# A change to a kernel

A Trainium2 kernel in raw Bass. Each change is traced through the code before it is run; then its result is given, and at the end why.

## The inputs

From the reference program:

~~~python
D_MODEL = 1024
BATCH = 1
SEQ = 256
DEPTH = 2
CTX_LEN = 256
GRID_W = 64
W_FOURIER = D_MODEL // 2
N_FOURIER_GROUPS = 4
W_SSM = D_MODEL // 2
SSM_GROUP = 16
N_SSM_GROUPS = W_SSM // SSM_GROUP
SSM_STATE = 64
DT_MIN = 1e-3
DT_MAX = 1e-1
D_FF = ((8 * D_MODEL // 3 + 255) // 256) * 256
N_EXPERTS = 8
TOP_K = 2
D_FF_EXPERT = 7 * D_MODEL // 2
N_DENSE = (DEPTH + 1) // 2
N_MOE = DEPTH // 2
OFF_SSM = W_FOURIER
OFF_GA = W_FOURIER + W_SSM
OFF_GB = OFF_GA + D_MODEL
IN_COLS = OFF_GB + D_MODEL
EPS = 1e-6
POS_BASE = 10000.0
kernel_name = 'fourier_s5_gated_moe_diffusion_block'
~~~

The reference program's inputs, by name, type and shape:

~~~text
x: float32 [1, 256, 1024]
c: float32 [1, 1024]
ctx: float32 [1, 256, 1024]
c_ctx: float32 [1024]
w_mod: float32 [2, 1024, 6144]
b_mod: float32 [2, 6144]
norm1_g: float32 [2, 1024]
norm2_g: float32 [2, 1024]
w_in: float32 [2, 1024, 3072]
w_four: float32 [2, 512, 1024]
ssm_a_re: float32 [2, 2, 32, 64]
ssm_a_im: float32 [2, 2, 32, 64]
ssm_log_dt: float32 [2, 2, 32]
ssm_b_re: float32 [2, 2, 32, 64, 16]
ssm_b_im: float32 [2, 2, 32, 64, 16]
ssm_c_re: float32 [2, 2, 32, 16, 64]
ssm_c_im: float32 [2, 2, 32, 16, 64]
ssm_d: float32 [2, 512]
w_glu_a: float32 [2, 512, 1024]
w_glu_b: float32 [2, 512, 1024]
w_out: float32 [2, 1024, 1024]
ffn_w_gate: float32 [1, 1024, 2816]
ffn_w_up: float32 [1, 1024, 2816]
ffn_w_down: float32 [1, 2816, 1024]
moe_w_router: float32 [1, 1024, 8]
moe_b_router: float32 [1, 8]
moe_w_gate: float32 [1, 8, 1024, 3584]
moe_w_up: float32 [1, 8, 1024, 3584]
moe_w_down: float32 [1, 8, 3584, 1024]
final_g: float32 [1024]
~~~

## The kernel

This version passes the check below. Parts that the changes do not touch are left out, as marked.

~~~python
from contextlib import ExitStack
import numpy as np
import concourse.bass as bass
from concourse import mybir
F32 = mybir.dt.float32
F32R = mybir.dt.float32r
I32 = mybir.dt.int32
U32 = mybir.dt.uint32
ALU = mybir.AluOpType
ACT = mybir.ActivationFunctionType
AX = mybir.AxisListType
P = 128
D = 1024
KD = D // P
CTX = 256
SEQ = 256
NT = CTX + SEQ
DEPTH = 2
WF = 512
MB = WF // P
CHUNK = 8
NCH = NT // CHUNK
ST = 64
SG = 16
# ... lines 25 to 31 left out
RING = 3
MRING = 3
SLOT = 4096
PLACES = KD // 2 * (SEQ // 64 + 64)
NLAG = 2 * CHUNK - 1
GW = NLAG * SG
ADA_TILES = 12 * DEPTH
# ... lines 39 to 44 stand in the diff
C_TRI, C_IOTA, C_CS, C_CN, C_SN = 282, 410, 666, 922, 1434
C_N = 1946
def constants():
# ... lines 48 to 52 left out
    c[:, C_E16:C_E16 + SG] = (p[:, None] % SG) == np.arange(SG)[None, :]
# ... lines 54 to 66 left out
def positions():
# ... lines 68 to 74 left out
    rows, cols = e[:, 0:KD // 2, ::64].reshape(P, -1), e[:, KD // 2:KD, 0:64].reshape(P, -1)
    return np.concatenate([rows, cols], axis=1)
def program(nc, a, out, bps, cks, gds, uds, yds):
    top = ExitStack()
    with top:
        def sem(name):
            return top.enter_context(nc.semaphore(name))
        def sb(stack, name, shape, dt=F32):
            return stack.enter_context(nc.sbuf_tensor(name, shape, dt))
# ... lines 84 to 121 left out
        bw_stored = [sem(f"bw_stored{i}") for i in range(2)]
        c_made = sem("c_made")
        b_masked = sem("b_masked")
        cw_stored = [sem(f"cw_stored{i}") for i in range(2)]
        lags_done = sem("lags_done")
        g_made = sem("g_made")
        g_stored = sem("g_stored")
        u_stored = sem("u_stored")
        pack_in = sem("pack_in")
        toep_in = sem("toep_in")
        y_stored = [sem(f"y_stored{i}") for i in range(2)]
# ... lines 133 to 156 left out
        def dense(keys, banks):
            for n, key in enumerate(keys):
                b = banks[n % len(banks)]
# ... lines 160 to 168 stand in the diff
                    lag_at[key] = ITS * key[1] + 4 * key[2] + 3
                else:
                    side_order.append(key)
        def blocks_of(l, names):
            return [(n, l, m) for n in names for m in range(4 if n in ("u", "f") else 8)]
        dense([("ss", 0, 0), ("inv", 0, 0)] + blocks_of(0, ("u", "ga", "f", "gb", "ya", "glub", "glua", "out")) + [("ss", 0, 1), ("inv", 0, 1)], (0, 1))
# ... lines 175 to 184 stand in the diff
            for m in range(part * PARTS[0], part * PARTS[0] + size):
                ffn_keys += [("gate", 0, m), ("up", 0, m)]
# ... lines 187 to 189 left out
        dense(blocks_of(1, ("u", "f", "ga", "gb", "ya", "glub", "glua")), (0, 1, 2, 3))
        side([("dft1", 1, m, t) for m in range(4) for t in range(2, 4)])
        side([("E", 1, m, d) for m in range(4) for d in range(2)])
        side([("dft2", 1, m, 1) for m in range(4)])
        side([("Y", 1, mh, c) for mh in range(2) for c in range(2)])
# ... lines 195 to 198 left out
        def place(key):
            b, n = bank_of[key]
            if key in dense_at:
                return ps[:, b, :], dense_done, bank_free[b], dense_at[key], n
            if key in lag_at:
                return ps[:, b, :], lags_done, bank_free[b], lag_at[key], n
            return ps[:, b, :], side_done, bank_free[b], side_at[key], n
        def bank_for(pe, key):
            bank, _, free, _, n = place(key)
# ... lines 208 to 210 left out
        def arrived(eng, key):
            bank, done, free, i, _ = place(key)
            eng.wait_ge(done, i + 1)
            return bank, free
        def taken(eng, key):
            _, _, free, _, n = place(key)
# ... lines 217 to 231 left out
        for i, key in enumerate(ffn_tiles):
# ... lines 233 to 277 left out
        early = ExitStack()
# ... lines 279 to 282 left out
        mid = ExitStack()
        mix = ExitStack()
        zt = sb(mix, "zt", [P, CHUNK, 2, 32])
        lam1 = sb(mix, "lam1", [P, 2, 2 * 32])
# ... lines 287 to 297 stand in the diff
        mixed = ExitStack()
        Gh = sb(mixed, "Gh", [P, KD, SEQ], F32R)
        mixed.close()
        BP0 = sb(mix, "BP0", [P, 2, 4, P])
        BWs = sb(mix, "BWs", [P, 4, 2, P])
        mixed_low = ExitStack()
        Gl = sb(mixed_low, "Gl", [P, KD, NT], F32R)
        mixed_low.close()
        G = sb(mix, "G", [P, KD, NT])
# ... lines 307 to 310 left out
        GR = sb(mix, "GR", [P, 2 * SLOT])
        G2 = GR[:, 0:SLOT].rearrange("p (k t) -> p k t", k=KD)
        R3 = GR[:, SLOT:2 * SLOT]
        Q = R3.rearrange("p (a m c) -> p a m c", a=4, m=4)
        par = ExitStack()
        zi = sb(par, "zi", [P, 2, 2 * 32])
        ldt = sb(par, "ldt", [P, 2 * 32])
        zs = sb(par, "zs", [P, 14, 2 * 32])
        zint = sb(par, "zint", [P, 2 * 32], I32)
# ... lines 320 to 326 stand in the diff
        turns.close()
        out_high2 = ExitStack()
# ... lines 329 to 344 stand in the diff
        hid = sb(ffn_whole, "hid", [P, max(PARTS), NT])
        ffn_whole.close()
        ffn = ExitStack()
# ... lines 348 to 351 left out
        ffn.close()
        mid.close()
# ... lines 354 to 375 left out
        S = sb(moe, "S", [P, 2, 2 * P], F32R)
# ... lines 377 to 456 left out
        def _(sp):
            sp.dma_start(silu_c[:], a["cT"]).then_inc(cond_in, 16)
            sp.dma_start(con[:, 0:C_FIRST], a["con"][:, 0:C_FIRST]).then_inc(con_in, 16)
            def ring_load(key):
                n = stream_at[key]
                if n == 1:
                    for t, name in ((bmod, "bmod"), (gains, "gains")):
                        sp.dma_start(t[:], a[name]).then_inc(vectors_in, 16)
                if n == RING:
                    for i, key_ in enumerate((("mod", 0, 3), ("w_in", 0, 1))):
                        sp.dma_start(GR[:, SLOT * i:SLOT * i + SLOT], tile_src(key_)).then_inc(ahead_in[i], 16)
                    sp.dma_start(raw[:].rearrange("p a r c h -> p (a r c h)"), a["bc"][0]).then_inc(raw_in, 16)
                    sp.dma_start(con[:, C_FIRST:C_N], a["con"][:, C_FIRST:C_N]).then_inc(inputs_in, 16)
                    for t, name in ((dskip, "dskip"), (wrt, "wrt"), (brt, "brt")):
# ... lines 471 to 477 stand in the diff
                if n >= RING:
                    before = stream[n - RING]
                    if before[0] == "mod":
                        sp.wait_ge(mod_rows_done, before[2] + 1)
                    else:
                        _, done, _, at, _ = place(last_use[before])
                        sp.wait_ge(done, at + 1)
                src = tile_src(key)
                sp.dma_start(ring[n % RING][:, 0:src.shape[-1]], src).then_inc(landed[n % RING], 16)
            def pack_load(l):
                sp.wait_ge(u_stored, 16 * 4 * (l + 1))
# ... lines 489 to 492 left out
            def toep_load(l):
                sp.wait_ge(g_stored, 16 * 2 * (l + 1))
                for m in range(4):
                    _, done, _, at, _ = place(("dft2", l, m, 1))
                    sp.wait_ge(done, at + 1)
# ... lines 498 to 501 left out
            def ys_move(l, mh):
# ... lines 503 to 507 left out
                for j in range(CHUNK):
                    sp.dma_start(dv.rearrange("m (g p) (j c) -> j p (m g) c", p=SG, j=CHUNK)[j],
                                 yv[SG * j:SG * j + SG]).then_inc(y_stored[mh], 16)
                sp.wait_ge(y_stored[mh], 16 * CHUNK * (l + 1))
                sp.dma_start(pack[:, 2 * mh:2 * mh + 2, 0:CHUNK * n], dv.rearrange("m p c -> p m c")).then_inc(ys_in, 16)
# ... lines 513 to 525 left out
            def begin(pas):
                if pas:
                    sp.wait_ge(low_done, NE * 2 * TILES)
                for t in range(MRING):
                    load(t, 0, NE * pas)
            def expert(e, pas):
                x = e + NE * pas
                for t in range(MRING, TILES + MRING):
                    if pas == 0 and e == NE - 1 and t >= TILES:
                        continue
                    sp.wait_ge(low_done, x * (2 * TILES) + 2 * (t - MRING) + 2)
# ... lines 537 to 542 left out
            sp.wait_ge(dense_done, dense_at[("out", DEPTH - 1, 7)] + 1)
            begin(0)
            sp.wait_ge(count_ready, 1)
# ... lines 546 to 548 left out
            with sp.If(most > P):
# ... lines 550 to 552 left out
                sp.wait_ge(mlanded[MRING - 1], 16 * (2 * NE * TILES // MRING + 1))
            for q in range(4):
                sp.wait_ge(out_ready, 2 * q + 2)
                sp.dma_start(out[:, 2 * q:2 * q + 2, :], fin[:, 2 * q:2 * q + 2, :]).then_inc(out_stored, 16)
            sp.wait_ge(out_stored, 16 * 4)
        @block.scalar
        def _(act):
# ... lines 560 to 576 left out
            def mod_rows(t):
                if t % 4 < 3:
                    return
                act.wait_ge(mod_rows_done, t + 1)
                if t >= 4:
# ... lines 582 to 609 stand in the diff
                    nc.scalar.activation(dst.rearrange("p (g r c) -> p r g c", g=4, r=2)[:, r],
                                         bank.rearrange("p (g c) -> p g c", g=4), ACT.Copy).then_inc(free, 1)
                if l == 1:
# ... lines 613 to 633 stand in the diff
                taken(act, key)
                act.dma_start(uds[l, m], stage[:, m, :]).then_inc(u_stored, 16)
            def stage_y(l, mh):
                n = NCH - HALF_C * l
# ... lines 638 to 644 stand in the diff
                    dst = stage[:].rearrange("p m t -> p (m t)")[:, 16 * n * mh:16 * n * mh + 16 * n]
                    nc.scalar.activation(dst.rearrange("p (g c n) -> p c g n", c=2, n=n)[:, c],
# ... lines 647 to 650 left out
            def root(k, l, n):
                bank, free = arrived(act, (k, l, n))
                rows = slice(ST if (l, n) == (1, 1) else 0, P)
                nc.scalar.activation(rms[rows, 0:P], bank[rows, 0:P], ACT.Sqrt, scale=1.0 / D,
                                     bias=epst[rows, 0:1]).then_inc(free, 1)
            def evac(key, dst, func=ACT.Copy, cols=NT):
                bank, free = arrived(act, key)
                nc.scalar.activation(dst, bank[:, 0:cols], func).then_inc(free, 1)
            def weights_high(i):
                if i >= 2:
                    _, done, _, at, _ = place(last_use[split_tiles[i - 2]])
                    act.wait_ge(done, at + 1)
# ... lines 663 to 688 left out
            for l in range(DEPTH):
                t0 = CTX * l
                n = NT - t0
# ... lines 692 to 696 left out
                for m in range(4):
                    stage_u(l, m)
# ... lines 699 to 752 stand in the diff
                        masked(1, m - 4)
                        store_reads(1, m - 4)
                    evac(("glub", l, m), aT[:, m, t0:NT], ACT.Sigmoid, n)
# ... lines 756 to 767 left out
                if l == 1:
                    for m in range(8):
                        act.wait_ge(mix_ready, 8 + m + 1)
                        nc.scalar.activation(Gh[:, m, :], G[:, m, CTX:NT], ACT.Copy).then_inc(mixed_high, 1)
# ... lines 772 to 811 left out
            def take_high(pas, i, what, dst, par=0):
                b, _, u = misc_use(pas, i, what, par)
                act.wait_ge(misc_done, u + 1)
                nc.scalar.activation(dst, ps[:, 6 + b, :], ACT.Copy).then_inc(misc_high, 1)
            def take_weights(pas, i, par, to):
                b, _, u = misc_use(pas, i, ("W", 0), par)
# ... lines 818 to 875 left out
        def _(dve):
# ... lines 877 to 935 left out
            def poles():
                link(V.tensor_scalar(w, n, 0.25, BIG, ALU.mult, ALU.add))
                link(V.tensor_scalar(w, w, BIG, None, ALU.subtract))
                link(V.scalar_tensor_tensor(n, w, -4.0, n, ALU.mult, ALU.add))
                link(V.tensor_tensor(w, n, n, ALU.mult))
                link(V.tensor_scalar(qb, w, 4.0, None, ALU.is_equal))
                link(V.tensor_scalar(qa, n, 0.0, None, ALU.is_equal))
                link(V.tensor_tensor(qa, qa, qb, ALU.subtract))
                link(V.tensor_scalar(qb, n, 1.0, None, ALU.is_equal))
                link(V.tensor_scalar(w, n, -1.0, None, ALU.is_equal))
                link(V.tensor_tensor(qb, qb, w, ALU.subtract))
                er = z[6]
                lr, li = lam1[:, 0, :], lam1[:, 1, :]
                link(V.tensor_tensor(w, qa, c, ALU.mult))
                link(V.tensor_tensor(z[12], qb, s, ALU.mult))
                link(V.tensor_tensor(w, w, z[12], ALU.subtract))
                link(V.tensor_tensor(lr, w, er, ALU.mult))
                link(V.tensor_tensor(w, qa, s, ALU.mult))
                link(V.tensor_tensor(z[12], qb, c, ALU.mult))
                link(V.tensor_tensor(w, w, z[12], ALU.add))
                link(V.tensor_tensor(li, w, er, ALU.mult))
                l1, d1, d2 = z[12], z[1], z[2]
                link(V.tensor_scalar(l1, lr, 1.0, None, ALU.subtract))
                link(V.tensor_tensor(d1, are, are, ALU.mult))
                link(V.tensor_tensor(d2, aim, aim, ALU.mult))
                link(V.tensor_tensor(d1, d1, d2, ALU.add))
                link(V.reciprocal(d1, d1))
                link(V.tensor_tensor(z[3], l1, are, ALU.mult))
                link(V.tensor_tensor(z[7], li, aim, ALU.mult))
                link(V.tensor_tensor(z[3], z[3], z[7], ALU.add))
                link(V.tensor_tensor(wv[:, 0, :], z[3], d1, ALU.mult))
                link(V.tensor_tensor(z[3], li, are, ALU.mult))
                link(V.tensor_tensor(z[7], l1, aim, ALU.mult))
                link(V.tensor_tensor(z[3], z[3], z[7], ALU.subtract))
                link(V.tensor_tensor(wv[:, 1, :], z[3], d1, ALU.mult))
            def power(k0, k1, by):
# ... lines 972 to 978 left out
                V.tensor_tensor(x3, A_r, b_i, ALU.mult)
# ... lines 980 to 996 stand in the diff
                wr, wi = (wv[:, r, 32 * l:32 * l + 32].unsqueeze(2).to_broadcast([P, 32, SG]) for r in range(2))
                br, bi = raw[:, 0, 0], raw[:, 0, 1]
                V.tensor_tensor(x1, wr, br, ALU.mult)
                V.tensor_tensor(x2, wi, bi, ALU.mult)
                V.tensor_tensor(x3, wr, bi, ALU.mult)
                link(V.tensor_tensor(x4, wi, br, ALU.mult))
                V.tensor_tensor(br, x1, x2, ALU.subtract)
                V.tensor_tensor(bi, x3, x4, ALU.add).then_inc(bbar_ready, 1)
                dve.wait_ge(bbar_ready, l + 1)
            def spread(l, n, which, dst, ks):
# ... lines 1007 to 1013 left out
                v_r, v_i = (raw[:, which, r, c0:c0 + 4, :].unsqueeze(2).to_broadcast([P, 4, cnt_, SG]) for r in range(2))
                x1, x2 = (v[:, 0:4 * cnt_ * SG].rearrange("p (g k h) -> p g k h", g=4, h=SG) for v in (tmp, rms))
# ... lines 1016 to 1020 left out
                if which == 0:
# ... lines 1022 to 1028 stand in the diff
                        _, done, _, at, _ = place(("turn", l, n - back, r))
                        dve.wait_ge(done, at + 1)
                v = BPs[b][:].rearrange("p r g (j h) -> p r g j h", h=SG)
                j0 = 0 if d else CHUNK - 1
                for r in range(2):
                    V.tensor_copy(v[:, r, :, j0, :], raw[:, 0, r, c0:c0 + 4, :])
                js = slice(1, CHUNK) if d else slice(0, CHUNK - 1)
                ks = list(range(1, CHUNK)) if d else list(range(CHUNK - 1, 0, -1))
                spread(l, n, 0, [v[:, r, :, js, :] for r in range(2)], ks).then_inc(powers_made, 1)
                dve.wait_ge(powers_made, ITS * l + n + 1)
            def out_powers(l, n):
                d, b = n % 2, n % 2
                c0 = 8 * (n // 2) + 4 * d
                if n == 0:
                    if l == 0:
                        dve.wait_ge(u_stored, 16 * 4)
# ... lines 1045 to 1057 stand in the diff
                v = CWs[b][:].rearrange("p r g (k h) -> p r g k h", h=SG)
                q0 = 0 if d else CHUNK
                V.tensor_copy(v[:, 0, :, q0, :], raw[:, 1, 0, c0:c0 + 4, :])
                V.tensor_scalar(v[:, 1, :, q0, :], raw[:, 1, 1, c0:c0 + 4, :], -1.0, None, ALU.mult)
                qs = slice(1, CHUNK + 1) if d else slice(0, CHUNK)
                ks = list(range(1, CHUNK + 1)) if d else list(range(CHUNK, 0, -1))
                spread(l, n, 1, [v[:, r, :, qs, :] for r in range(2)], ks).then_inc(c_made, 1)
# ... lines 1065 to 1073 stand in the diff
                o = SG * (CHUNK - 1)
                for m in range(2):
                    last = V.scalar_tensor_tensor(Gs[:, m, o:o + SG], con[:, C_E16:C_E16 + SG],
                                                  dskip[:, l, 2 * mh + m:2 * mh + m + 1], Gs[:, m, o:o + SG],
                                                  ALU.mult, ALU.add)
                last.then_inc(g_made, 1)
            def mod_columns(n_):
                lo, hi = (MOD_BATCH[n_ - 1] if n_ else 0), MOD_BATCH[n_]
                dve.wait_ge(mod_cols_done, hi // 4)
                V.tensor_tensor(modf[:, 4 * lo:4 * hi, :],
                                ps[:, 3, 8 * lo:8 * hi].rearrange("p (a c) -> p a c", c=2),
                                bmodf[:, 4 * lo:4 * hi].unsqueeze(2).to_broadcast([P, 4 * (hi - lo), 2]),
                                ALU.add).then_inc(mod_cols_taken, 1)
                dve.wait_ge(mod_cols_taken, n_ + 1)
# ... lines 1088 to 1094 left out
            def invert(l, n_):
                taken(dve, ("ss", l, n_))
                rows = slice(ST if (l, n_) == (1, 1) else 0, P)
                V.reciprocal(rms[rows, 0:P], rms[rows, 0:P]).then_inc(inv_ready, 1)
# ... lines 1099 to 1123 left out
            def weights_low(i):
                s_, w_ = stream_at[split_tiles[i]] % RING, tile_src(split_tiles[i]).shape[-1]
# ... lines 1126 to 1128 left out
            def out_weights_low(i):
                s_ = stream_at[out_tiles[i]] % RING
# ... lines 1131 to 1137 left out
            def residual(key, l, m, gate, lo, squares=True):
                bank, free = arrived(dve, key)
                for s_ in range(lo // CTX, 2):
                    v = hT[:, m, 256 * s_:256 * s_ + 256]
                    last = V.scalar_tensor_tensor(v, bank[:, 256 * s_ - lo:256 * s_ - lo + 256],
                                                  modv[:, l, gate + m, s_:s_ + 1], v, ALU.mult, ALU.add)
# ... lines 1144 to 1148 left out
            for l in range(DEPTH):
                t0 = CTX * l
# ... lines 1151 to 1162 stand in the diff
                    for k in range(ITS):
                        in_powers(0, k)
# ... lines 1165 to 1176 left out
                with dve.Fori(0, NCH // UN) as i:
                    for u in range(UN):
# ... lines 1179 to 1182 left out
                        V.tensor_tensor(sc1[:], now, l8r, ALU.mult).then_inc(scan_step, 1)
                        V.tensor_tensor(sc2[:, ::-1, :], now, l8x, ALU.mult).then_inc(scan_step, 1)
                        dve.wait_ge(scan_step, sb0 + i * (4 * UN) + 4 * u + 1)
                        V.tensor_tensor(sc1[:], sc1[:], nxt, ALU.add).then_inc(scan_step, 1)
                        dve.wait_ge(scan_step, sb0 + i * (4 * UN) + 4 * u + 3)
                        V.tensor_tensor(nxt, sc1[:], sc2[:], ALU.add).then_inc(scan_step, 1)
                    dve.wait_ge(scan_step, sb0 + i * (4 * UN) + 4 * UN)
                scans[0] = sb0 + 4 * NCH
                if l == 0:
# ... lines 1192 to 1204 stand in the diff
                if l == 0:
                    for k in range(4):
                        out_powers(1, k)
                for m in range(8):
                    taken(dve, ("glub", l, m))
                    taken(dve, ("gb", l, m))
                    bank, free = arrived(dve, ("glua", l, m))
                    V.tensor_tensor(aT[:, m, t0:NT], aT[:, m, t0:NT], bank[:, 0:n_], ALU.mult).then_inc(free, 1)
# ... lines 1213 to 1215 left out
                    V.tensor_tensor(G[:, m, t0:NT], G[:, m, t0:NT], G2[:, m, t0:NT], ALU.add).then_inc(mix_ready, 1)
# ... lines 1217 to 1237 left out
                if l == 0:
                    for b in range(2):
                        dve.wait_ge(cw_stored[b], 16 * ITS)
                    dve.wait_ge(g_stored, 16 * 4)
# ... lines 1242 to 1317 left out
            def take_low(pas, i, what, high, low, par=0):
                b, _, u = misc_use(pas, i, what, par)
                dve.wait_ge(misc_high, high_use(pas, i, what, par))
                V.tensor_tensor(low, ps[:, 6 + b, :], high.bitcast(F32), ALU.subtract).then_inc(misc_taken[b], 1)
            def scatter(pas, i, j, par=0):
                b, _, u = misc_use(pas, i, ("S", j), par)
# ... lines 1324 to 1405 left out
        def _(pe):
            mm = nc.tensor.matmul
            def mod_sums(t):
                if t == 3:
                    pe.wait_ge(ahead_in[0], 16)
                    wv = GR[:, 0:SLOT].rearrange("p (k c) -> p k c", k=KD)
                else:
                    n = stream_at[("mod", 0, t)]
                    pe.wait_ge(landed[n % RING], 16 * (n // RING + 1))
                    wv = ring[n % RING][:].rearrange("p (k c) -> p k c", k=KD)
                if t and t % 4 == 0:
                    pe.wait_ge(mod_rows_taken, t // 4)
                for k in range(KD):
                    g = 32 * (k % 4)
                    last = mm(ps[g:g + 8, 2, :], silu4[:, k, t % 4, :], wv[:, k, :],
                              start=(t % 4 == 0 and k < 4), stop=(t % 4 == 3 and k >= 4), skip_group_check=True)
                last.then_inc(mod_rows_done, 1)
            def mod_turn(t):
                if t % 4 < 3:
                    return
                pe.wait_ge(mod_rows_taken, t // 4 + 1)
                if t - 3 in MOD_BATCH:
                    pe.wait_ge(mod_cols_taken, MOD_BATCH.index(t - 3) + 1)
                cols = ps[:, 3, 8 * t - 24:8 * t + 8].rearrange("p (t q c) -> p q t c", t=4, q=4)
                for q in range(4):
                    last = mm(cols[:, q], mrow[:, P * q:P * q + P],
# ... lines 1432 to 1438 stand in the diff
                    for g in range(4):
                        last = nc.tensor.transpose(bank[:, P * g:P * g + P], BPs[b][:, r, g, :], ident)
                    last.then_inc(side_done, 1)
            def lags(l, n):
                b = n % 2
                mh, q = n // 4, n % 4
                pe.wait_ge(c_made, ITS * l + n + 1)
                pe.wait_ge(b_masked, 2 * (ITS * l + n + 1))
                bank = bank_for(pe, ("lag", l, mh)) if q == 0 else place(("lag", l, mh))[0]
                o = GW * (q // 2) + (SG * (CHUNK - 1) if q % 2 else 0)
                s_ = 0 if q % 2 else SG
# ... lines 1450 to 1456 stand in the diff
            pe.wait_ge(mod_bank_zero, 1)
            def slot(key):
# ... lines 1459 to 1461 left out
            def product(key, pairs, cols=NT, blocks=None):
# ... lines 1463 to 1467 left out
                last.then_inc(place(key)[1], 1)
            def split_product(key, wh, wl, xh, xl, n, blocks, tile):
# ... lines 1470 to 1481 left out
                last.then_inc(place(key)[1], 1)
# ... lines 1483 to 1491 left out
            def inverse_rows(l, n):
                g0 = 2 if (l, n) == (1, 1) else 0
                rows = slice(32 * g0, P)
# ... lines 1495 to 1508 left out
            def split_outputs():
                banks = [bank_for(pe, ("out", 1, m)) for m in range(8)]
# ... lines 1511 to 1530 left out
            def split_inputs():
                for name, i in (("u", len(ffn_tiles)), ("f", len(ffn_tiles) + 1)):
                    t0 = CTX if name == "f" else 0
# ... lines 1534 to 1536 left out
                    banks = [bank_for(pe, (name, 1, m)) for m in range(4)]
# ... lines 1538 to 1565 left out
            for l in range(DEPTH):
                t0 = CTX * l
# ... lines 1568 to 1576 left out
                for m in range(4 if l == 0 else 0):
                    product(("u", l, m), [(w[:, k, P * m:P * m + P], aT[:, k, :]) for k in range(KD)],
                            blocks=(a_ready, 0) if m == 0 else None)
                    if l == 0 and m == 1:
                        mod_sums(4)
                def gate_a(k):
# ... lines 1583 to 1609 stand in the diff
                if l == 0:
                    for n in (ITS - 2, ITS - 1):
                        for r in range(2):
                            taken(pe, ("turn", 0, n, r))
                for m in range(4):
# ... lines 1615 to 1617 left out
                    for d in range(2):
                        bank = bank_for(pe, ("E", l, m, d))
                        for g in range(4):
                            for r in range(2):
                                o = (2 * g + r) * NCH
                                for c in range(2):
                                    rows = slice(ST * c, ST * c + ST)
                                    u_ = pack4[:, m, 2 * g + c, :]
                                    o_ = bank[rows, o:o + NCH]
                                    if d:
                                        u_ = u_.rearrange("p (s c) -> p s c", s=2)[:, :, ::-1]
                                        o_ = o_.rearrange("p (s c) -> p s c", s=2)
# ... lines 1630 to 1640 stand in the diff
                    first_transform()
                for m in range(4):
                    for s in range(l, 2):
                        pairs = []
                        for k in range(2):
                            t = 2 * s + k
                            taken(pe, ("dft1", l, m, t))
# ... lines 1648 to 1653 stand in the diff
                    pe.wait_ge(a_copied, KD)
                for name, tile in ((("gb", 4),) if l == 0 else (("ga", 2), ("gb", 4))):
                    for h in range(2):
                        w = slot(("w_in", l, tile + h))[:].rearrange("p (k c) -> p k c", k=KD)
# ... lines 1658 to 1672 stand in the diff
                    banks = [bank_for(pe, ("Y", l, mh, c)) for c in range(2)]
                    if mh == 0:
                        pe.wait_ge(scan_step, 4 * NCH * (l + 1))
                    for i in range(8):
                        m, g = 2 * mh + i // 4, i % 4
                        for d in range(2):
                            for r in range(2):
                                for c in range(2):
                                    rows = slice(ST * c, ST * c + ST)
# ... lines 1682 to 1688 left out
                    if mh == 0:
                        pe.wait_ge(toep_in, 16 * CHUNK * (l + 1))
                    for i in range(8):
                        m, g = 2 * mh + i // 4, i % 4
                        for c in range(2):
                            q = 8 * m + 2 * g + c
                            last = mm(banks[c][:, NCH * i:NCH * i + NCH], R3[:, P * q:P * q + P],
# ... lines 1696 to 1698 left out
                w = slot(("w_four", l, 0))[:].rearrange("p (k c) -> p k c", k=MB)
                for m in range(4):
# ... lines 1701 to 1708 stand in the diff
                    w = slot(("w_" + name[:3] + "_" + name[3], l, 0))[:].rearrange("p (k c) -> p k c", k=MB)
                    pe.wait_ge(ys_in, 16 * 2 * (l + 1))
                    for m in range(8):
                        product((name, l, m), [(w[:, k, P * m:P * m + P], pack[:, k, 0:CHUNK * n]) for k in range(MB)], n_)
                        if l == 0 and name == "glub" and m >= 4:
                            lags(1, m - 4)
                        if l == 0 and name == "glub" and m == 0:
                            mod_turn(10)
# ... lines 1717 to 1732 left out
                if l == 0:
                    for i_, (name, _, t) in enumerate(ffn_tiles):
# ... lines 1735 to 1745 left out
                        else:
                            if t == 0:
                                pe.wait_ge(hid_low, sum(PARTS[:part + 1]))
# ... lines 1749 to 1776 left out
            mm(ps[:, 7, 32:40], ones, sel[:, 1, :], start=False, stop=True).then_inc(rank_done, 1)
            pe.wait_ge(ftok_low, 4)
            def misc(pas, i, what, par=0):
                b, n, _ = misc_use(pas, i, what, par)
# ... lines 1781 to 1819 left out
            def gathered(pas, i, par):
                for g in range(2, 4):
                    b, n, _ = misc_use(pas, i, ("G", g), par)
                    pe.wait_ge(misc_taken[b], n + 1)
            def pair(pas, i):
                for par in range(2):
# ... lines 1826 to 1828 left out
                    for t, (kind, c) in enumerate(moe_order):
                        buf = (par + t) % 2
                        high = x * (2 * TILES) + 2 * t
                        if kind == "down":
# ... lines 1833 to 1835 left out
                            b, n, _ = misc_use(pas, i, ("T", c), par)
# ... lines 1837 to 1964 left out
def declare(nc, arrays):
# ... lines 1966 to 1969 left out
    gds = nc.dram_tensor("gds", (DEPTH, MB, P, GW), F32, kind="Internal").ap()
# ... lines 1971 to 1982 left out
~~~

## The check

Each version is built for the chip and then run in the instruction-level simulator with its race detector on. The run must end, and the outputs must be finite and agree with the reference within bounds. A version can fail by a data race, a semaphore race, a deadlock, NaN or inf, wrong values, a read of memory that it has not written, or a refusal by the build. The simulator fills memory that was never written with NaN and refuses most reads of bytes that still belong to an earlier tile.

## Change 1, to the kernel above

~~~diff
--- before.py
+++ after.py
@@ -39,6 +39,8 @@
 MOD_BATCH = (4, 8, 12, ADA_TILES)
 FFN_MOD = 12
 ITS = 2 * MB
+NBP = 5
+TURNED = ((0, 1, 2, 4, 6), (3, 5, 7))
 HALF_C = NCH // 2
 C_ID, C_ONE, C_SEL, C_E16, C_MC = 0, 128, 256, 264, 280
 C_FIRST = 282
@@ -160,9 +162,9 @@
                 bank_of[key] = (b, uses[b])
                 uses[b] += 1
                 dense_order.append(key)
-        def side(keys):
+        def side(keys, banks=(4, 5, 6, 7)):
             for n, key in enumerate(keys):
-                b = 4 + n % 4
+                b = banks[n % len(banks)]
                 bank_of[key] = (b, uses[b])
                 uses[b] += 1
                 if key[0] == "lag":
@@ -175,10 +177,11 @@
         side([("turn", 0, n, r) for n in range(ITS) for r in range(2)])
         side([("E", 0, m, d) for m in range(4) for d in range(2)])
         side([("dft1", 0, m, t) for m in range(4) for t in range(4)]
-             + [("dft2", 0, m, s) for m in range(4) for s in range(2)])
-        side([("lag", 0, mh) for mh in range(2)])
+             + [("dft2", 0, m, s) for m in range(4) for s in range(2)], (5, 6, 7))
+        side([("lag", 0, mh) for mh in range(2)], (4,))
+        side([("turn", 1, n, r) for n in range(2) for r in range(2)])
         side([("Y", 0, mh, c) for mh in range(2) for c in range(2)])
-        side([("turn", 1, n, r) for n in range(ITS) for r in range(2)])
+        side([("turn", 1, n, r) for n in range(2, ITS) for r in range(2)])
         side([("lag", 1, mh) for mh in range(2)])
         ffn_keys = []
         for part, size in enumerate(PARTS):
@@ -287,11 +290,9 @@
         wv = sb(mix, "wv", [P, 2, 2 * 32])
         raw = sb(mix, "raw", [P, 2, 2, 32, SG])
         tmp = sb(mix, "tmp", [P, 32 * SG])
-        work1 = ExitStack()
-        CW1 = sb(work1, "CW1", [P, 2, 4, (CHUNK + 1) * SG])
-        LB1 = sb(work1, "LB1", [P, 4, 2, 32])
-        Gs1 = sb(work1, "Gs1", [P, 2, GW])
-        work1.close()
+        masks = ExitStack()
+        LBs = [sb(masks, f"LB{i}", [P, 4, 2, 32]) for i in range(ITS)]
+        masks.close()
         later = ExitStack()
         aT2 = sb(later, "aT2", [P, KD, SEQ])
         later.close()
@@ -320,7 +321,7 @@
         par.close()
         uF = sb(mix, "uF", [P, MB, NT])
         prep = ExitStack()
-        BP1 = sb(prep, "BP1", [P, 2, 4, P])
+        BPh = [sb(prep, f"BPh{i}", [P, 2, 4, P]) for i in range(NBP - 1)]
         prep.close()
         turns = ExitStack()
         BW1 = sb(turns, "BW1", [P, 4, 2, P])
@@ -329,16 +330,15 @@
         OH0 = sb(out_high2, "OH0", [P, SLOT], F32R)
         out_high2.close()
         H = sb(mix, "H", [P, NCH + 1, 2, 32])
+        sc1 = sb(mix, "sc1", [P, 2, 32])
+        sc2 = sb(mix, "sc2", [P, 2, 32])
         work = ExitStack()
-        CW0 = sb(work, "CW0", [P, 2, 4, (CHUNK + 1) * SG])
-        LB0 = sb(work, "LB0", [P, 4, 2, 32])
-        Gs0 = sb(work, "Gs0", [P, 2, GW])
+        CWs = [sb(work, f"CW{i}", [P, 2, 4, (CHUNK + 1) * SG]) for i in range(2)]
+        Gs = sb(work, "Gs", [P, 2, GW])
         work.close()
         stage = sb(mix, "stage", [P, MB, NT])
-        sc1 = sb(mix, "sc1", [P, 2, 32])
-        sc2 = sb(mix, "sc2", [P, 2, 32])
         mix.close()
-        BPs, CWs, LBs, Gss = [BP0, BP1], [CW0, CW1], [LB0, LB1], [Gs0, Gs1]
+        BPs = [BP0] + BPh
         pack4 = pack[:].rearrange("p m (g c) -> p m g c", g=8)
         sg = sb(mid, "sg", [P, 2, NT])
         ffn_whole = ExitStack()
@@ -471,7 +471,7 @@
                         sp.dma_start(t[:], a[name]).then_inc(inputs_in, 16)
                 if key[0] == "bp":
                     for b in range(2):
-                        sp.wait_ge(bw_stored[b], 16 * 2 * (key[2] + 1))
+                        sp.wait_ge(bw_stored[b], 16 * sum(n_ < 4 * (key[2] + 1) for n_ in TURNED[b]))
                 if key[0] == "ck":
                     for b in range(2):
                         sp.wait_ge(cw_stored[b], 16 * (4 * key[1] + 2 * (key[2] + 1)))
@@ -582,28 +582,25 @@
                     act.wait_ge(mod_cols_done, t // 4)
                 nc.scalar.activation(mrow[:], ps[:, 2, :], ACT.Copy).then_inc(mod_rows_taken, 1)
             def masked(l, n):
-                b = n % 2
                 c0 = 8 * (n // 2) + 4 * (n % 2)
                 act.wait_ge(bbar_ready, l + 1)
-                if l == 0 and n == 0:
-                    act.wait_ge(u_stored, 16 * 4)
+                if n == 0:
+                    for r in range(2):
+                        _, done, _, at, _ = place(("turn", l, ITS - 1, r))
+                        act.wait_ge(done, at + 1)
                 if l == 1 and n == 0:
-                    for mh in range(2):
-                        act.wait_ge(y_stored[mh], 16 * CHUNK)
-                if l == 1 and n == 1:
-                    for bw in bw_stored:
-                        act.wait_ge(bw, 16 * ITS // 2)
-                if n >= 2:
-                    act.wait_ge(lags_done, ITS * l + n - 1)
+                    for b in range(2):
+                        act.wait_ge(bw_stored[b], 16 * len(TURNED[b]))
                 for c in range(2):
-                    nc.scalar.activation(LBs[b][:].rearrange("p g r (c h) -> p c r g h", c=2)[:, c],
+                    nc.scalar.activation(LBs[n][:].rearrange("p g r (c h) -> p c r g h", c=2)[:, c],
                                          raw[:, 0, :, c0:c0 + 4, :], ACT.Copy,
                                          scale=con[:, C_MC + c:C_MC + c + 1]).then_inc(b_masked, 1)
             def turned(l, n):
                 mh, q = n // 4, n % 4
-                BW = (BWs, BW1)[n % 2]
-                if l == 1 and n >= 2:
-                    act.wait_ge(bw_stored[n % 2], 16 * (n // 2))
+                b = 0 if n in TURNED[0] else 1
+                BW = (BWs, BW1)[b]
+                if l == 1 and TURNED[b].index(n):
+                    act.wait_ge(bw_stored[b], 16 * TURNED[b].index(n))
                 for r in range(2):
                     bank, free = arrived(act, ("turn", l, n, r))
                     dst = GR[:, SLOT * mh + D * q:SLOT * mh + D * q + D] if l == 0 else BW[:].rearrange("p g r c -> p (g r c)")
@@ -613,21 +610,22 @@
                     for r in range(2):
                         taken(act, ("turn", l, n, r))
                     act.dma_start(bps[mh][:, D * q:D * q + D], BW[:].rearrange("p g r c -> p (g r c)"))\
-                        .then_inc(bw_stored[n % 2], 16)
+                        .then_inc(bw_stored[b], 16)
             def store_reads(l, n):
                 b = n % 2
-                o = 0 if n % 2 == 0 else SG
+                o = 0 if b == 0 else SG
                 act.wait_ge(c_made, ITS * l + n + 1)
                 act.dma_start(cks[2 * l + n // 4][:, D * (n % 4):D * (n % 4) + D].rearrange("p (a c) -> p a c", a=8),
                               CWs[b][:].rearrange("p r g c -> p (r g) c")[:, :, o:o + P]).then_inc(cw_stored[b], 16)
             def store_lags(l, mh):
                 act.wait_ge(g_made, 2 * l + mh + 1)
-                act.dma_start(gds[l, 2 * mh:2 * mh + 2].rearrange("m p c -> p m c"), Gss[mh][:]).then_inc(g_stored, 16)
+                act.dma_start(gds[l, 2 * mh:2 * mh + 2].rearrange("m p c -> p m c"), Gs[:]).then_inc(g_stored, 16)
             def stage_u(l, m):
                 key = ("u", l, m)
                 bank, free = arrived(act, key)
                 if l == 1 and m == 0:
-                    act.wait_ge(cw_stored[0], 16 * ITS)
+                    for b in range(2):
+                        act.wait_ge(cw_stored[b], 16 * ITS)
                     act.wait_ge(g_stored, 16 * 4)
                 nc.scalar.activation(stage[:, m, :].rearrange("p (j c) -> p j c", j=CHUNK),
                                      bank.rearrange("p (c j) -> p j c", j=CHUNK), ACT.Copy).then_inc(free, 1)
@@ -638,7 +636,8 @@
                 for c in range(2):
                     bank, free = arrived(act, ("Y", l, mh, c))
                     if mh == 0 and c == 0 and l == 0:
-                        act.wait_ge(cw_stored[0], 16 * 4)
+                        for b in range(2):
+                            act.wait_ge(cw_stored[b], 16 * 4)
                         act.wait_ge(g_stored, 16 * 2)
                     if mh == 0 and c == 0 and l == 1:
                         act.wait_ge(u_stored, 16 * 8)
@@ -699,54 +698,59 @@
                     if l == 0 and m == 1:
                         mod_rows(4)
                 if l == 0:
-                    for k in range(4):
+                    for i in range(4):
+                        turned(0, i)
+                    evac(("ga", l, 0), G[:, 0, t0:NT], ACT.Sigmoid, n)
+                    for i in range(4, ITS):
+                        turned(0, i)
+                    for i in range(ITS):
+                        masked(0, i)
+                    for k in range(1, 8):
                         evac(("ga", l, k), G[:, k, t0:NT], ACT.Sigmoid, n)
-                        turned(0, 2 * k)
-                        turned(0, 2 * k + 1)
                         if k == 1:
                             mod_rows(5)
-                    masked(0, 0)
-                    masked(0, 1)
-                    for k in range(4, 8):
-                        evac(("ga", l, k), G[:, k, t0:NT], ACT.Sigmoid, n)
                         if k == 5:
                             mod_rows(6)
                 for m in range(4):
                     evac(("f", l, m), uF[:, m, t0:NT], cols=n)
                     if l == 0 and m == 1:
                         mod_rows(7)
+                    if l == 0 and m >= 2:
+                        store_reads(0, m - 2)
                 for m in range(4):
                     for t in range(2 * l, 4):
                         evac(("dft1", l, m, t), Q[:, t, m, :], cols=2 * P)
+                    if l == 0 and m >= 2:
+                        store_reads(0, m)
                 for m in range(4):
                     for s in range(l, 2):
                         evac(("dft2", l, m, s), uF[:, m, s * 256:s * 256 + 256], cols=256)
+                    if l == 0 and m == 2:
+                        store_lags(0, 0)
+                        store_reads(0, 4)
                 if l == 1:
                     for m in range(8):
                         evac(("ga", l, m), G[:, m, t0:NT], ACT.Sigmoid, n)
                 if l == 0:
                     mod_rows(8)
                 for m in range(8):
+                    evac(("gb", l, m), G2[:, m, t0:NT], ACT.Sigmoid, n)
+                    if l == 0 and m < 3:
+                        store_reads(0, 5 + m)
                     if l == 0 and m == 3:
-                        store_lags(0, 0)
-                    evac(("gb", l, m), G2[:, m, t0:NT], ACT.Sigmoid, n)
-                    if l == 0 and m < 4:
-                        for i in range(2 * m, 2 * m + 2):
-                            store_reads(0, i)
-                        for i in range(2 * m + 2, 2 * m + 4):
-                            if i < ITS:
-                                masked(0, i)
-                    if l == 0 and m == 4:
                         store_lags(0, 1)
                         act.wait_ge(b_masked, 2 * ITS)
                         act.dma_start(raw[:].rearrange("p a r c h -> p (a r c h)"), a["bc"][1]).then_inc(raw_in, 16)
                     if l == 0 and m == 5:
                         mod_rows(9)
+                        turned(1, 0)
+                if l == 0:
+                    turned(1, 1)
                 stage_y(l, 0)
                 stage_y(l, 1)
                 if l == 0:
-                    for m in range(8):
-                        turned(1, m)
+                    for i in range(2, ITS):
+                        turned(1, i)
                     mod_rows(10)
                 for m in range(8):
                     if l == 0 and m >= 4:
@@ -980,17 +984,15 @@
                 link(V.tensor_tensor(x4, A_i, b_r, ALU.mult))
                 V.tensor_tensor(zt[:, k0 + by - 1:k1 + by, 0, :], x1, x2, ALU.subtract)
                 link(V.tensor_tensor(zt[:, k0 + by - 1:k1 + by, 1, :], x3, x4, ALU.add))
-            def tables(l):
+            def powers(l):
                 link(V.tensor_copy(zt[:, 0], lam1[:, :, 32 * l:32 * l + 32]))
                 power(1, 1, 1)
                 power(1, 2, 2)
                 power(1, 4, 4)
                 V.tensor_copy(L8[:, 0:2, :], zt[:, CHUNK - 1])
                 V.tensor_scalar(L8[:, 2, :], zt[:, CHUNK - 1, 1, :], -1.0, None, ALU.mult)
+            def tables(l):
                 dve.wait_ge(raw_in, 16 * (l + 1))
-                if l:
-                    dve.wait_ge(cw_stored[1], 16 * 4)
-                    dve.wait_ge(g_stored, 16 * 2)
                 flat = BP0[:].rearrange("p r g c -> p (r g c)")
                 x1, x2, x3, x4 = (v.rearrange("p (c h) -> p c h", h=SG)
                                   for v in (tmp[:], rms[:], flat[:, 0:512], flat[:, 512:1024]))
@@ -1022,7 +1024,7 @@
                     return V.tensor_tensor(dst[1], dst[1], x2, ALU.add)
                 return V.scalar_tensor_tensor(dst[1], x2, -1.0, dst[1], ALU.mult, ALU.subtract)
             def in_powers(l, n):
-                d, b, back = n % 2, (n % 2 if l == 0 else 0), 2 - l
+                d, b, back = n % 2, (n % NBP if l == 0 else 0), (NBP if l == 0 else 1)
                 c0 = 8 * (n // 2) + 4 * d
                 if n >= back:
                     for r in range(2):
@@ -1045,13 +1047,6 @@
                     else:
                         for mh in range(2):
                             dve.wait_ge(y_stored[mh], 16 * CHUNK)
-                if n == 1:
-                    for r in range(2):
-                        _, done, _, at, _ = place(("turn", l, ITS - 1, r))
-                        dve.wait_ge(done, at + 1)
-                    if l == 1:
-                        for bw in bw_stored:
-                            dve.wait_ge(bw, 16 * ITS // 2)
                 if n >= 2:
                     dve.wait_ge(lags_done, ITS * l + n - 1)
                     dve.wait_ge(cw_stored[b], 16 * (4 * l + n // 2))
@@ -1065,9 +1060,8 @@
                 dve.wait_ge(c_made, ITS * l + n + 1)
             def lag_rows(l, mh):
                 key = ("lag", l, mh)
-                Gs = Gss[mh]
-                if l:
-                    dve.wait_ge(g_stored, 16 * 2)
+                if 2 * l + mh:
+                    dve.wait_ge(g_stored, 16 * (2 * l + mh))
                 bank, free = arrived(dve, key)
                 V.tensor_copy(Gs[:].rearrange("p m c -> p (m c)"), bank[:, 0:2 * GW]).then_inc(free, 1)
                 taken(dve, key)
@@ -1151,12 +1145,13 @@
                 n_ = NT - t0
                 if l == 0:
                     invert(0, 0)
+                    poles()
+                    powers(0)
                     dve.wait_ge(vectors_in, 2 * 16)
                     mod_columns(0)
                     norm_gain(0, 0)
                 norm(l, 0)
                 if l == 0:
-                    poles()
                     dve.wait_ge(con_in, 16)
                     dve.wait_ge(inputs_in, 4 * 16)
                     tables(0)
@@ -1192,13 +1187,16 @@
                     mod_columns(1)
                     for k in range(ITS):
                         out_powers(0, k)
-                        if k == 5:
+                        if k == 4:
                             lag_rows(0, 0)
                     lag_rows(0, 1)
+                    powers(1)
                     tables(1)
+                    in_powers(1, 0)
+                    in_powers(1, 1)
                 for m in range(8):
-                    if l == 0:
-                        in_powers(1, m)
+                    if l == 0 and m < 6:
+                        in_powers(1, m + 2)
                     taken(dve, ("ga", l, m))
                     bank, free = arrived(dve, ("ya", l, m))
                     V.tensor_tensor(G[:, m, t0:NT], G[:, m, t0:NT], bank[:, 0:n_], ALU.mult).then_inc(free, 1)
@@ -1432,7 +1430,7 @@
                               con[:, C_SEL:C_SEL + 8].rearrange("p (t c) -> p t c", c=2), start=True, stop=True)
                 last.then_inc(mod_cols_done, 1)
             def turn(l, n):
-                b = n % 2 if l == 0 else 0
+                b = n % NBP if l == 0 else 0
                 pe.wait_ge(powers_made, ITS * l + n + 1)
                 for r in range(2):
                     bank = bank_for(pe, ("turn", l, n, r))
@@ -1450,7 +1448,7 @@
                 for r in range(2):
                     for g in range(4):
                         rows = slice(32 * g, 32 * g + 32)
-                        last = mm(bank[rows, o:o + P], LBs[b][:, g, r, :], CWs[b][:, r, g, s_:s_ + P],
+                        last = mm(bank[rows, o:o + P], LBs[n][:, g, r, :], CWs[b][:, r, g, s_:s_ + P],
                                   start=(q == 0 and r == 0), stop=(q == 3 and r == 1), skip_group_check=True)
                 last.then_inc(lags_done, 1)
             pe.wait_ge(silu_c_ready, 1)
@@ -1583,27 +1581,27 @@
                     w = slot(("w_in", l, 2 + k // 4))[:].rearrange("p (k c) -> p k c", k=KD)
                     product(("ga", l, k), [(w[:, q, P * (k % 4):P * (k % 4) + P], aT[:, q, t0:NT]) for q in range(KD)], n_)
                 if l == 0:
-                    mod_turn(4)
-                    for k in range(4):
-                        gate_a(k)
-                        turn(0, 2 * k)
-                        turn(0, 2 * k + 1)
-                        if k == 1:
-                            mod_sums(5)
-                        if k == 2:
-                            mod_turn(5)
+                    for i in range(4):
+                        turn(0, i)
+                    gate_a(0)
+                    for i in range(4, ITS):
+                        turn(0, i)
                 def fourier_in():
                     wf = slot(("w_in", l, 0))[:].rearrange("p (k c) -> p k c", k=KD)
                     for m in range(4):
                         product(("f", l, m), [(wf[:, k, P * m:P * m + P], aT[:, k, t0:NT]) for k in range(KD)], n_)
                         if l == 0 and m == 1:
                             mod_sums(7)
+                        if l == 0 and m >= 2:
+                            lags(0, m - 2)
                 def first_transform():
                     pe.wait_ge(inputs_in, 4 * 16)
                     for m in range(4):
                         taken(pe, ("f", l, m))
                         for t in range(2 * l, 4):
                             product(("dft1", l, m, t), [(uF[:, m, P * t:P * t + P], con[:, C_CS:C_CS + 256])], 256)
+                        if l == 0 and m >= 2:
+                            lags(0, m)
                 if l == 1:
                     first_transform()
                 pe.wait_ge(pack_in, 16 * CHUNK * (l + 1))
@@ -1630,11 +1628,12 @@
                                     last = mm(o_, w[:, d, g, r, rows], u_, start=True, stop=True)
                         last.then_inc(side_done, 1)
                 if l == 0:
-                    for k in range(4, 8):
+                    for k in range(1, 8):
                         gate_a(k)
+                        if k == 1:
+                            mod_sums(5)
                         if k == 5:
                             mod_sums(6)
-                    mod_turn(6)
                     fourier_in()
                     mod_turn(7)
                 if l == 0:
@@ -1648,6 +1647,8 @@
                             pairs += [(Q[:, t, m, 0:P], con[:, C_CN + 256 * k:C_CN + 256 * k + 256]),
                                       (Q[:, t, m, P:2 * P], con[:, C_SN + 256 * k:C_SN + 256 * k + 256])]
                         product(("dft2", l, m, s), pairs, 256)
+                    if l == 0 and m == 2:
+                        lags(0, 4)
                 if l == 0:
                     mod_sums(8)
                 if l:
@@ -1658,15 +1659,13 @@
                         for m in range(4):
                             product((name, l, 4 * h + m),
                                     [(w[:, k, P * m:P * m + P], aT2[:, k, :] if l else aT[:, k, :]) for k in range(KD)], n_)
-                            if l == 0 and h == 0:
-                                if m == 0:
-                                    mod_turn(8)
-                                lags(0, 2 * m)
-                                lags(0, 2 * m + 1)
+                            if l == 0 and h == 0 and m < 3:
+                                lags(0, 5 + m)
                             if l == 0 and (h, m) == (1, 1):
                                 mod_sums(9)
-                        if l == 0 and h == 1:
-                            mod_turn(9)
+                                turn(1, 0)
+                if l == 0:
+                    turn(1, 1)
                 n = NCH - HALF_C * l
                 for mh in range(2):
                     w = slot(("ck", l, mh))[:].rearrange("p (m d r g c) -> p m d r g c", m=2, d=2, r=2, g=4)
@@ -1701,8 +1700,8 @@
                     taken(pe, ("dft2", l, m, 1))
                 for m in range(8):
                     product(("ya", l, m), [(w[:, k, P * m:P * m + P], uF[:, k, t0:NT]) for k in range(MB)], n_)
-                    if l == 0:
-                        turn(1, m)
+                    if l == 0 and 1 <= m < 7:
+                        turn(1, m + 1)
                 if l == 0:
                     mod_sums(10)
                 for name in ("glub", "glua"):
~~~

### Trace

1. Hunks in diff order.
- Constants: `NBP = 5` and `TURNED`.
- `side`: gains a bank list. Layer-0 dft1/dft2 go to banks 5 to 7 and `lag` 0 to bank 4. Layer-1 turns 0 and 1 move before `Y` 0.
- SBUF: eight `LBs` under `masks`, four `BPh`, `sc1`/`sc2` moved below `work`, two `CWs`, one `Gs`.
- SP: the `bp` wait counts by `TURNED`.
- ACT: `masked`, `turned`, `store_lags`, `stage_u` and `stage_y` change waits and buffers. The layer-0 sequence of `turned`, `masked`, `store_reads` and `store_lags` is reordered.
- DVE: `tables` is split into `powers` and `tables`. `in_powers` uses five buffers, `out_powers` loses its n == 1 waits, and `lag_rows` uses one `Gs`. `poles` and `powers` move, as do `in_powers(1, …)`.
- PE: `turn` and `lags` calls move, and `mod_turn` calls are removed. `lags(0, 0..4)` go into `fourier_in`, `first_transform` and the dft2 loop.

2. Do `LBs` lie over live data? One LB is 4·2·32·4 = 1024 bytes, so eight take 8192. After `masks.close()`, `BP0` (4096) and `BWs` (4096) cover the same range. `masked(0, 0)` first waits for `("turn", l, ITS - 1, r)`, so every transpose out of `BP0` is done. `tables(1)` writes `BP0` after `lag_rows(0, 1)`, whose key has `lag_at` = 7 and therefore waits `lags_done` ≥ 8. In layer 1, `masked(1, 0)` also waits `16 * len(TURNED[b])`, so the DMAs reading `BWs` have landed. Closed.

3. Does `BW1` overwrite `H` while `Y` reads it? `BW1` and `H` start at the same address. Before `stage_y`, only `turned(1, 0)` and `turned(1, 1)` run; both are in `TURNED[0]` and use `BWs`. `turned(1, 3)` is the first user of `BW1`, after `stage_y(l, 1)`. For n = 1 the wait is 16, for n = 4 it is 48, and for n = 5 it is 16 on the other semaphore. The SP waits are 48 and 16 for half 0, then 80 and 48. Closed.

4. Does `stage` collide with `CWs`? `work` is 2·4608 + 1920 = 11136 bytes and `stage` is 8192 from the same start. `stage_y(0, 0)` now waits both `cw_stored` at 64 and `g_stored` at 32. `out_powers(0, 0)` waits `u_stored` at 64. Closed by those lines in layer 0. The peak may rise by 2944 bytes; the total cannot be formed.

5. Are the side keys produced in list order? PE issues turns 0 to 7, E, dft1, dft2, `turn(1, 0)`, `turn(1, 1)`, Y, then `turn(1, 2..7)`. The list has the same order. The removed calls `mod_turn(4)`, `(5)`, `(6)`, `(8)` and `(9)` return at `if t % 4 < 3`, so nothing is lost. Closed.

6. Do the moved `lags` fit DVE's order? PE in layer 0, after E and `gate_a(1..7)`, runs `fourier_in()` and then `mod_turn(7)`. Inside, for m = 1, `mod_sums(7)` is issued. For m = 2, after the product, comes `lags(0, 0)`, which executes `pe.wait_ge(c_made, ITS * l + n + 1)`, that is `c_made` ≥ 1. For m = 3 it needs 2.

7. Who raises `c_made`? Only `out_powers`, through `spread(...).then_inc(c_made, 1)`. The first call is `out_powers(0, 0)`, in the DVE block after the scan. The printed lines there are `mod_columns(1)`, then `for k in range(ITS): out_powers(0, k)`. So DVE must pass `mod_columns(1)` first.

8. What does `mod_columns(1)` wait for? `lo, hi` = `MOD_BATCH[0], MOD_BATCH[1]` = 4, 8, and the line is `dve.wait_ge(mod_cols_done, hi // 4)`, which is 2. `mod_cols_done` rises by 1 at the end of a `mod_turn(t)` with t % 4 == 3. So `mod_turn(3)` gives 1 and `mod_turn(7)` gives 2.

9. Could the second count come before `lags(0, 0)`? `mod_turn(7)` waits `mod_rows_taken` ≥ 2. That increment comes from ACT's `mod_rows(7)`, which needs `mod_rows_done` ≥ 8 from `mod_sums(7)`. `mod_sums(7)` sits inside `fourier_in` at m = 1, and the only `mod_turn(7)` printed is the line after `fourier_in()`. `mod_turn(11)` is later still. No earlier t supplies the second count.

10. The cycle, engine by engine:
- PE stands in `lags(0, 0)` on `c_made` ≥ 1, with `mod_turn(7)` behind it in its program.
- DVE stands in `mod_columns(1)` on `mod_cols_done` ≥ 2, with `out_powers(0, 0)` behind it.
- ACT evacuates f for m = 0 and 1, runs `mod_rows(7)` and evacuates f for m = 2. It then stops in `store_reads(0, 0)`, also on `c_made` ≥ 1.

The Trainium skill's architecture overview gives each engine its own instruction stream, synchronized only through semaphores, so nothing takes PE past its blocked wait to the later `mod_turn(7)`. Before the change, `lags(0, 0)` came in the gb loop, after `mod_turn(7)`, and the counts met.

11. The remaining lag chain would otherwise be consistent. `out_powers(0, 2)` needs `lags_done` ≥ 1 and `cw_stored[0]` ≥ 16, and `lag_rows(0, 0)` after k = 4 needs `lags_done` ≥ 4, supplied by `lags(0, 3)` in the dft1 loop. `lags(0, 4)` waits for bank 4, freed by that `lag_rows`. None of this is reached.

12. Another place is uncertain: E, with its `pack_in` wait, now precedes `gate_a(1..3)`. Where SP calls `pack_load` among the ring loads is left out, so whether that also blocks cannot be told. If it did, the outcome would have the same form.

13. Weighing: the overlays of `LBs`, `BW1` and `CWs` close on explicit waits. The cycle between `lags(0, 0)` and `mod_columns(1)` does not depend on timing and rests wholly on printed lines. The forecast is a deadlock in layer 0: PE on `c_made`, DVE on `mod_cols_done`.

Verdict before the run: it deadlocks (chance of passing: 3 in 100).

### Result

The version deadlocked.

~~~text
DeadlockException: Deadlock detected!
simulate(): machine quiescent with 6 timeline(s) still parked — deadlock:
  Core 0: PE waits for DVE, DVE waits for PE.
  The program has branches, so an instruction said to be still to come may never run.
  Core 0: PE is stuck at I-7203 (EventSemaphore, just before kernel.py:1451): c_made (Sem125) is 0 and must be >= 1. DVE I-3603 (TensorScalarPtr, kernel.py:1025) would add 1, but comes 9 instructions after I-3592, where DVE is stuck; 15 more instructions would add to it.
  Core 0: DVE is stuck at I-3592 (TensorTensor, kernel.py:1077): mod_cols_done (Sem119) is 1 and must be >= 2. PE I-7236 (Matmult, kernel.py:1429) would add 1, but comes 30 instructions after I-7203, where PE is stuck; 4 more instructions would add to it.
  Core 0: SP is stuck at I-92 (DMACopy, kernel.py:486): dense_done (Sem151) is 17 and must be >= 18. PE I-7220 (Matmult, kernel.py:1465) would add 1, but comes 16 instructions after I-7203, where PE is stuck; 162 more instructions would add to it.
  Core 0: PL is stuck at I-18493 (EventSemaphore): barrier_Pool_Activation_PE_DVE_SP_gather (Sem96) is 0 and must be >= 4. SP I-18490 (Drain, just after kernel.py:556) would add 1, but comes 368 instructions after I-92, where SP is stuck; 3 more instructions would add to it.
  Core 0: ACT is stuck at I-966 (DMACopy, kernel.py:618): c_made (Sem125) is 0 and must be >= 1. DVE I-3603 (TensorScalarPtr, kernel.py:1025) would add 1, but comes 9 instructions after I-3592, where DVE is stuck; 15 more instructions would add to it.
~~~

## Trying a fix

Steps 6 to 10 already found this fault: PE at `lags(0, 0)` sees `c_made` 0 against 1, and DVE at `mod_columns(1)` sees `mod_cols_done` 1 against 2. The repair moves `mod_columns(1)` behind `lag_rows(0, 1)`, so the early lags stay where the change put them.

~~~diff
--- before.py
+++ after.py
@@ -1185,5 +1185,4 @@
                 scans[0] = sb0 + 4 * NCH
                 if l == 0:
-                    mod_columns(1)
                     for k in range(ITS):
                         out_powers(0, k)
@@ -1191,4 +1190,5 @@
                             lag_rows(0, 0)
                     lag_rows(0, 1)
+                    mod_columns(1)
                     powers(1)
                     tables(1)
~~~

After the scan DVE goes straight to `out_powers(0, 0)`, which raises `c_made` for PE and ACT. PE issues `mod_turn(7)` before `lags(0, 2)`, so the second `mod_cols_done` precedes the moved wait. `mod_turn(11)` still waits for `mod_cols_taken` at 2. The remaining lag, store and turn waits of layer 0 close on printed lines. The risks are an unprinted earlier reader of batch 1 and a race or ring-order fault that the deadlock hid; both look smaller than the evidence for success. Chance of passing: 82 in 100.

The patched version passed the check.

The pass confirms that the place of the wait on `mod_cols_done`, ahead of `out_powers(0, 0)`, closed the cycle, and that no second fault stood behind it in the check; the patched version was not run on a chip. The patch cures the cycle and keeps the early lags. It gives up adding the second batch of columns ahead of `out_powers(0, 0)`, so that work now stands before `powers(1)`. The moved hunks were not tested one by one.

## Why change 1 failed

The deciding rule comes from the code: on each of two engines, the increment that the other waits for stands behind a blocked wait, so neither count can be reached. Before the change the same `mod_columns(1)` line was safe, because `lags(0, 0)` stood in the gb loop, after `mod_turn(7)`. A chip would hang too, since the Trainium skill's page on debugging hangs names an unsatisfiable set of semaphore waits as a cause.

The trace in hindsight. The forecast of a deadlock was right, and steps 7 to 10 decided it; they hold.

Step 12 rested on left-out lines, the place where SP calls `pack_load`. The result settles that doubt, since PE got past E and into `fourier_in()`. Step 11's lag chain was not reached in the failing run; the patched version has the same chain and completes. Step 4's total could not be formed, but the version did build.

To carry over. When work on one engine is moved ahead of a later signal of that engine, check whether the producer it now waits for must first pass a wait on that very signal. Compare program order on both engines with the counts each wait needs.
